# Reordered accumulation in the MoE token gather after routing, and a later slot for the gate matmuls

A Trainium2 kernel in Tile, reviewed for correctness before it was run.

## The reference

~~~python
import math
import jax, jax.numpy as jnp
from jax import lax
import numpy as np
D_MODEL = 1024
BATCH = 1
SEQ = 256
DEPTH = 2
CHUNK = 64
N_A = DEPTH // 2
N_B = DEPTH - N_A
EPS = 1e-6
POOL_WINDOWS = (2, 4, 8, 16)
N_POOL = len(POOL_WINDOWS)
POOL_GD = D_MODEL // N_POOL
N_HEADS = 8
QK_NOPE = 128
QK_ROPE = 64
V_DIM = 128
Q_RANK = 384
KV_RANK = 256
ROPE_THETA = 10000.0
ATTN_SCALE = 1.0 / math.sqrt(QK_NOPE + QK_ROPE)
Q_BLOCK = 128
N_GROUPS = 4
EXPERTS_PER_GROUP = 8
N_EXPERTS = N_GROUPS * EXPERTS_PER_GROUP
TOP_K = 2
D_EXPERT = 512
ROW_BLOCK = 256
kernel_name = "yoco_pool_mla_hier_moe"
def rms_norm(x, g):
    xf = x.astype(jnp.float32)
    y = xf * lax.rsqrt(jnp.mean(xf * xf, axis=-1, keepdims=True) + EPS)
    return (y * g.astype(jnp.float32)).astype(x.dtype)
def rope_tables(seq, dtype):
    half = QK_ROPE // 2
    inv = ROPE_THETA ** (-jnp.arange(half, dtype=jnp.float32) / half)
    ang = jnp.arange(seq, dtype=jnp.float32)[:, None] * inv[None, :]
    return jnp.cos(ang).astype(dtype), jnp.sin(ang).astype(dtype)
def apply_rope(x, cos, sin):
    half = QK_ROPE // 2
    x1, x2 = x[..., :half], x[..., half:]
    return jnp.concatenate([x1 * cos - x2 * sin, x2 * cos + x1 * sin], axis=-1)
def pool_mixer(h, w, b, scale):
    B, S, D = h.shape
    hg = h.reshape(B, S, N_POOL, POOL_GD).astype(jnp.float32)
    csum = jnp.pad(jnp.cumsum(hg, axis=1), ((0, 0), (1, 0), (0, 0), (0, 0)))
    t = jnp.arange(S)
    means = []
    for g, win in enumerate(POOL_WINDOWS):
        lo = jnp.maximum(t + 1 - win, 0)
        cnt = (t + 1 - lo).astype(jnp.float32)
        means.append((csum[:, 1:, g] - csum[:, lo, g]) / cnt[:, None])
    pooled = (jnp.stack(means, axis=2) - hg).astype(h.dtype)
    y = jnp.einsum('bsgc,gcd->bsgd', pooled, w) + b
    return y.reshape(B, S, D) * scale
def shared_kv(x, kv_in_norm, w_dkv, kv_norm, w_uk, w_uv, cos, sin):
    B, S, _ = x.shape
    hs = rms_norm(x, kv_in_norm)
    ckv = hs @ w_dkv
    c_kv = rms_norm(ckv[..., :KV_RANK], kv_norm)
    k_rope = apply_rope(ckv[..., KV_RANK:], cos, sin)
    k_nope = (c_kv @ w_uk).reshape(B, S, N_HEADS, QK_NOPE)
    v = (c_kv @ w_uv).reshape(B, S, N_HEADS, V_DIM)
    return k_nope, k_rope, v
def mla_attention(h, k_nope, k_rope, v, wq_down, q_norm, wq_up, wo, cos, sin):
    B, S, _ = h.shape
    cq = rms_norm(h @ wq_down, q_norm)
    q = (cq @ wq_up).reshape(B, S, N_HEADS, QK_NOPE + QK_ROPE)
    q_nope = q[..., :QK_NOPE]
    q_rope = apply_rope(q[..., QK_NOPE:], cos[:, None, :], sin[:, None, :])
    nb = S // Q_BLOCK
    qn_b = q_nope.reshape(B, nb, Q_BLOCK, N_HEADS, QK_NOPE).transpose(1, 0, 2, 3, 4)
    qr_b = q_rope.reshape(B, nb, Q_BLOCK, N_HEADS, QK_ROPE).transpose(1, 0, 2, 3, 4)
    k_chunk = jnp.arange(S) // CHUNK
    def attend(args):
        qn, qr, i = args
        s = (jnp.einsum('bqhd,bkhd->bhqk', qn, k_nope)
             + jnp.einsum('bqhr,bkr->bhqk', qr, k_rope)).astype(jnp.float32) * ATTN_SCALE
        q_chunk = (i * Q_BLOCK + jnp.arange(Q_BLOCK)) // CHUNK
        mask = k_chunk[None, :] <= q_chunk[:, None]
        s = jnp.where(mask[None, None], s, -jnp.inf)
        p = jax.nn.softmax(s, axis=-1).astype(v.dtype)
        return jnp.einsum('bhqk,bkhd->bqhd', p, v)
    o = lax.map(attend, (qn_b, qr_b, jnp.arange(nb)))
    o = o.transpose(1, 0, 2, 3, 4).reshape(B, S, N_HEADS * V_DIM)
    return o @ wo
def hier_moe(h, rg_w, rg_b, re_w, re_b, w_gate, w_up, w_down):
    B, S, D = h.shape
    T = B * S
    ht = h.reshape(T, D)
    gp = jax.nn.softmax((ht @ rg_w + rg_b).astype(jnp.float32), axis=-1)
    g_idx = jnp.argmax(gp, axis=-1)
    g_prob = jnp.take_along_axis(gp, g_idx[:, None], axis=-1)[:, 0]
    el = (ht @ re_w + re_b).astype(jnp.float32).reshape(T, N_GROUPS, EXPERTS_PER_GROUP)
    el = jnp.take_along_axis(el, g_idx[:, None, None], axis=1)[:, 0]
    top_p, top_i = lax.top_k(jax.nn.softmax(el, axis=-1), TOP_K)
    gates = g_prob[:, None] * top_p / jnp.sum(top_p, axis=-1, keepdims=True)
    expert_ids = (g_idx[:, None] * EXPERTS_PER_GROUP + top_i).astype(jnp.int32)
    N = T * TOP_K
    flat_e = expert_ids.reshape(N)
    flat_tok = jnp.arange(N, dtype=jnp.int32) // TOP_K
    flat_g = gates.reshape(N)
    order = jnp.argsort(flat_e, stable=True)
    sorted_e = flat_e[order]
    counts = jnp.bincount(flat_e, length=N_EXPERTS).astype(jnp.int32)
    padded = ((counts + ROW_BLOCK - 1) // ROW_BLOCK) * ROW_BLOCK
    pad_end = jnp.cumsum(padded)
    pad_start = pad_end - padded
    start = jnp.cumsum(counts) - counts
    dest = pad_start[sorted_e] + (jnp.arange(N, dtype=jnp.int32) - start[sorted_e])
    n_blocks = N // ROW_BLOCK + N_EXPERTS
    n_rows = n_blocks * ROW_BLOCK
    row_tok = jnp.zeros((n_rows,), jnp.int32).at[dest].set(flat_tok[order])
    row_w = jnp.zeros((n_rows,), jnp.float32).at[dest].set(flat_g[order])
    block_e = jnp.clip(jnp.searchsorted(pad_end, jnp.arange(n_blocks) * ROW_BLOCK, side='right'),
                       0, N_EXPERTS - 1).astype(jnp.int32)
    xb = ht[row_tok].reshape(n_blocks, ROW_BLOCK, D)
    def expert_block(args):
        xr, e = args
        return (jax.nn.silu(xr @ w_gate[e]) * (xr @ w_up[e])) @ w_down[e]
    y = lax.map(expert_block, (xb, block_e)).reshape(n_rows, D).astype(jnp.float32)
    out = jnp.zeros((T, D), jnp.float32).at[row_tok].add(y * row_w[:, None])
    return out.astype(h.dtype).reshape(B, S, D)
def setup_inputs(seed: int = 0) -> dict:
    key = jax.random.key(seed)
    ks = iter(jax.random.split(key, 32))
    f32 = jnp.float32
    def nrm(shape, fan_in):
        return jax.random.normal(next(ks), shape, f32) * (fan_in ** -0.5)
    def gain(shape):
        return 1.0 + 0.02 * jax.random.normal(next(ks), shape, f32)
    def small(shape, s=0.01):
        return s * jax.random.normal(next(ks), shape, f32)
    return {
        "x": jax.random.normal(next(ks), (BATCH, SEQ, D_MODEL), f32),
        "pool_norm": gain((N_A, D_MODEL)),
        "pool_w": nrm((N_A, N_POOL, POOL_GD, POOL_GD), POOL_GD),
        "pool_b": small((N_A, N_POOL, POOL_GD)),
        "pool_scale": gain((N_A, D_MODEL)),
        "kv_in_norm": gain((D_MODEL,)),
        "w_dkv": nrm((D_MODEL, KV_RANK + QK_ROPE), D_MODEL),
        "kv_norm": gain((KV_RANK,)),
        "w_uk": nrm((KV_RANK, N_HEADS * QK_NOPE), KV_RANK),
        "w_uv": nrm((KV_RANK, N_HEADS * V_DIM), KV_RANK),
        "attn_norm": gain((N_B, D_MODEL)),
        "wq_down": nrm((N_B, D_MODEL, Q_RANK), D_MODEL),
        "q_norm": gain((N_B, Q_RANK)),
        "wq_up": nrm((N_B, Q_RANK, N_HEADS * (QK_NOPE + QK_ROPE)), Q_RANK),
        "wo": nrm((N_B, N_HEADS * V_DIM, D_MODEL), N_HEADS * V_DIM),
        "ffn_norm": gain((DEPTH, D_MODEL)),
        "router_group_w": nrm((DEPTH, D_MODEL, N_GROUPS), D_MODEL),
        "router_group_b": small((DEPTH, N_GROUPS)),
        "router_expert_w": nrm((DEPTH, D_MODEL, N_EXPERTS), D_MODEL),
        "router_expert_b": small((DEPTH, N_EXPERTS)),
        "w_gate": nrm((DEPTH, N_EXPERTS, D_MODEL, D_EXPERT), D_MODEL),
        "w_up": nrm((DEPTH, N_EXPERTS, D_MODEL, D_EXPERT), D_MODEL),
        "w_down": nrm((DEPTH, N_EXPERTS, D_EXPERT, D_MODEL), D_EXPERT),
        "final_norm": gain((D_MODEL,)),
    }
def reference(x, pool_norm, pool_w, pool_b, pool_scale, kv_in_norm, w_dkv, kv_norm, w_uk, w_uv,
              attn_norm, wq_down, q_norm, wq_up, wo, ffn_norm, router_group_w, router_group_b,
              router_expert_w, router_expert_b, w_gate, w_up, w_down, final_norm):
    S = x.shape[1]
    cos, sin = rope_tables(S, x.dtype)
    k_nope = k_rope = v = None
    for l in range(DEPTH):
        if l < N_A:
            x = x + pool_mixer(rms_norm(x, pool_norm[l]), pool_w[l], pool_b[l], pool_scale[l])
        else:
            if l == N_A:
                k_nope, k_rope, v = shared_kv(x, kv_in_norm, w_dkv, kv_norm, w_uk, w_uv, cos, sin)
            j = l - N_A
            x = x + mla_attention(rms_norm(x, attn_norm[j]), k_nope, k_rope, v,
                                  wq_down[j], q_norm[j], wq_up[j], wo[j], cos, sin)
        x = x + hier_moe(rms_norm(x, ffn_norm[l]), router_group_w[l], router_group_b[l],
                         router_expert_w[l], router_expert_b[l], w_gate[l], w_up[l], w_down[l])
    return rms_norm(x, final_norm)
_drawn_inputs = setup_inputs
def setup_inputs(seed=0):
    import zlib
    import numpy as np
    out = dict(_drawn_inputs(seed))
    spreads = {}
    factors = {'pool_b': 3.36,
     'kv_in_norm': 6.262,
     'kv_norm': 8.0,
     'attn_norm': 5.256,
     'q_norm': 8.0,
     'router_group_b': 8.0,
     'router_expert_b': 3.828,
     'final_norm': 2.904}
    for name, (base, spread) in spreads.items():
        noise = np.random.default_rng([zlib.crc32(name.encode()), seed]).standard_normal(out[name].shape)
        drawn = base * np.exp(spread * noise) if base else spread * noise
        out[name] = __import__('jax').numpy.asarray(drawn.astype(out[name].dtype))
    for name, factor in factors.items():
        out[name] = (out[name] * factor).astype(out[name].dtype)
    return out
~~~

## The kernel before

This version passed the check below.

Parts that the change does not touch are left out, as marked.

~~~python
import math
from contextlib import ExitStack
import numpy as np
import concourse.bass as bass
import concourse.tile as tile
from concourse import mybir
from concourse.bass import ds
from concourse._compat import with_exitstack
F32 = mybir.dt.float32
BF16 = mybir.dt.bfloat16
F32R = mybir.dt.float32r
I32 = mybir.dt.int32
AF = mybir.ActivationFunctionType
OP = mybir.AluOpType
AX = mybir.AxisListType.X
P = 128
S = 256
D = 1024
DC = D // P
NH = 8
SCALE = 1.0 / math.sqrt(192.0)
EPS = 1e-6
WINDOWS = (2, 4, 8, 16)
NE = 32
CAP = 64
NPAIR = NE // 2
NQUAD = NE // 4
NB = 4
SLOTS = 22
NEG = -1e30
BIG = 1000.0
HIT = 1e30
WARM = (4, 5)
CHECK = 4
POOL_CHUNK = 0
MOE_CHUNK = (1, 1 + NPAIR * 12)
ATT_CHUNK = 1 + 2 * NPAIR * 12
NCHUNK = ATT_CHUNK + 11
C_POOLG, C_KVG, C_QG, C_CKVG, C_CQG, C_FFN, C_PB, C_PS, C_FN, C_COS, C_SIN, C_RW = \
    0, 8, 16, 24, 26, 29, 45, 53, 61, 69, 133, 197
C_END = C_RW + 2 * 288 + 4
@with_exitstack
def trunk(ctx: ExitStack, tc: tile.TileContext, x_d, w_d, small_d, rows_d, out_d):
    nc = tc.nc
    V, A, G, T = nc.vector, nc.scalar, nc.gpsimd, nc.tensor
    cst = ctx.enter_context(tc.tile_pool(name="cst", bufs=1))
    wk = ctx.enter_context(tc.tile_pool(name="wk", bufs=1))
    pp = ctx.enter_context(tc.tile_pool(name="pp", bufs=1, space=bass.MemoryType.PSUM))
    ctx.enter_context(tc.manual_schedule())
    PS_BUFS = {"g": 1, "u": 1, "t": 2, "c": 4}
    SB_BUFS = {"b4": 2, "b2": 4, "b1": 2}
    def ps(tag):
        return pp.tile([P, 512], F32, name="ps_" + tag, tag=tag, bufs=PS_BUFS[tag])
    def sb(shape, name, tag=None, bufs=1, dt=F32):
        return wk.tile(shape, dt, name=name, tag=tag or name, bufs=SB_BUFS.get(tag, bufs))
    def tokens(name, dt=F32):
        return cst.tile([P, 512], dt, name=name, tag="x", bufs=5)
# ... lines 58 to 63 left out
    xh = cst.tile([P, 2, D], F32R, name="xh")
    small = cst.tile([P, C_END], F32, name="small")
    nc.scalar.dma_start(small, small_d)
    rb = cst.tile([P, 2, 40], F32, name="rb")
    nc.scalar.dma_start(rb.rearrange("p l n -> p (l n)"),
# ... lines 69 to 78 left out
    def slot(dt=F32):
        return cst.tile([P, 2048], dt, name="slot", tag="slot", bufs=SLOTS)
    def load(n=1):
        for c in queue[:n]:
            where[c] = slot()
            if c in halved:
                for o in (0, 1024):
                    nc.sync.dma_start(where[c][:, o:o + 1024], w_d[c, :, o:o + 1024])
            else:
                nc.sync.dma_start(where[c], w_d[c])
        del queue[:n]
    def chunk(c):
        return where[c]
    def done(c, keep=False):
        del where[c]
        if keep:
            spare.append(c)
        else:
            load()
    def take(dt=F32):
# ... lines 99 to 107 left out
    dif = sb([P, P], "dif", "b1")
    G.iota(dif, pattern=[[1, P]], base=0, channel_multiplier=-1, allow_small_or_imprecise_dtypes=True)
    td = sb([P, 384], "td", "b2")
    G.iota(td[:, 0:256], pattern=[[1, 256]], base=0, channel_multiplier=-1, allow_small_or_imprecise_dtypes=True)
    G.iota(td[:, 256:384], pattern=[[1, 128]], base=0, channel_multiplier=-1, allow_small_or_imprecise_dtypes=True)
    cnt = sb([P, 16], "cnt")
    G.iota(cnt, pattern=[[1, 16]], base=1, channel_multiplier=0, allow_small_or_imprecise_dtypes=True)
    slot_no = cst.tile([P, CAP], F32, name="slot_no")
    G.iota(slot_no, pattern=[[1, CAP]], base=int(BIG), channel_multiplier=0, allow_small_or_imprecise_dtypes=True)
    half = cst.tile([P, 2], F32, name="half")
    G.memset(half, -0.5)
    ident = cst.tile([P, P], F32, name="ident")
    V.tensor_scalar(ident, dif, 0.0, None, op0=OP.is_equal)
    tri = cst.tile([P, P], BF16, name="tri")
    V.tensor_scalar(tri, dif, 0.0, None, op0=OP.is_gt)
    ones_bf = cst.tile([P, P], BF16, name="ones_bf")
    V.memset(ones_bf, 1.0)
    match = cst.tile([P, 2, 8], F32, name="match")
# ... lines 126 to 129 left out
    class Parts:
        def __init__(self, hi, lo):
            self.hi, self.lo = hi, lo
        def of(self, f):
            return Parts(f(self.hi), f(self.lo))
        def split(self, src):
            V.tensor_copy(self.hi, src)
            V.tensor_tensor(self.lo, src, self.hi.bitcast(F32), op=OP.subtract)
        def split_by(self, src, gains):
# ... lines 139 to 141 left out
            for f in n:
                V.scalar_tensor_tensor(self.lo[:, f], src[:, f], gains[:, f:f + 1], self.hi[:, f].bitcast(F32),
                                       op0=OP.mult, op1=OP.subtract)
    def product(o, a, b, start=True, stop=True):
        T.matmul(o, a.hi, b.hi, start=start, stop=False)
        T.matmul(o, a.hi, b.lo, start=False, stop=False)
        T.matmul(o, a.lo, b.hi, start=False, stop=stop)
    band = band_slot[:, 0:1536].rearrange("p (w t) -> p w t", w=4)
    rc = sb([P, 4, 16], "rc", "b1")
    ahead = sb([P, 384], "ahead", "b2")
    V.tensor_scalar(ahead, td, 0.0, BIG, op0=OP.is_lt, op1=OP.mult)
    V.tensor_add(ahead, ahead, td)
    for w, win in enumerate(WINDOWS):
        V.tensor_scalar(rc[:, w], cnt, float(win), 1.0 / win, op0=OP.min, op1=OP.mult)
        V.tensor_scalar(band[:, w], ahead, float(win), 1.0 / win, op0=OP.is_lt, op1=OP.mult)
    V.reciprocal(rc, rc)
    V.tensor_mul(band[:, :, 0:16], band[:, :, 0:16], rc)
    for o in (0, 256):
        V.tensor_sub(band[:, :, o:o + P], band[:, :, o:o + P], ident[:, None, :].to_broadcast([P, 4, P]))
    acc = sb([P, 2, 2], "acc")
    rstd = sb([P, 2], "rstd_p")
    for i, (o, n) in enumerate(((0, 256), (256, 128))):
        for hh in range(2):
            junk = sb([P, 512], "junk", "b4")
# ... lines 166 to 169 left out
    def evac(k, dst, src):
        if k % 2:
            A.copy(dst, src)
        else:
            V.tensor_copy(dst, src)
    def by_row(col, dst):
        for hh in range(2):
            p = ps("t")
            for k in range(4):
                c = col + 4 * hh + k
                T.transpose(p[:, k * P:(k + 1) * P], small[:, c:c + 1].to_broadcast([P, P]), ident)
            A.copy(dst[:, hh * 512:(hh + 1) * 512], p)
        return dst
# ... lines 183 to 185 left out
    for w in range(4):
        p = ps("c")
        for j in range(2):
            c = 2 * w + j
            T.matmul(p[:, j * 256:(j + 1) * 256], x(0, c * P, P), band[:, w, 0:256],
                     start=True, stop=False, skip_group_check=True)
            T.matmul(p[:, j * 256 + P:(j + 1) * 256], x(1, c * P, P), band[:, w, 256:384],
                     start=False, stop=True, skip_group_check=True)
        for j in range(2):
            c = 2 * w + j
            g = small[:, C_POOLG + c:C_POOLG + c + 1]
            if j:
                A.mul(pooled[:, c], p[:, j * 256:(j + 1) * 256], g)
            else:
                V.tensor_scalar(pooled[:, c], p[:, j * 256:(j + 1) * 256], g, None, op0=OP.mult)
    for l in range(2):
        w = small[:, C_RW + 288 * l:C_RW + 288 * (l + 1)].rearrange("p (k n) -> p k n", n=36)
        g = small[:, C_FFN + 8 * l:C_FFN + 8 * l + 8]
        G.tensor_tensor(w, w, g[:, :, None].to_broadcast([P, DC, 36]), op=OP.mult)
    G.memset(small[:, C_RW + 576:C_END], 0.0)
    pw = chunk(POOL_CHUNK)
    for i in range(2):
# ... lines 208 to 230 left out
        r.lg = sb([P, 2, 40], "lg")
        r.g8 = sb([P, 2, 8], "g8")
        r.e8 = sb([P, 2, 8], "e8")
        r.el = sb([P, 2, NE], "el")
        r.mb = sb([P, 2, NE], "mb", dt=BF16)
        r.gw = sb([P, 2, NE], "gw")
        r.pos = sb([P, 2, NE], "pos")
        r.acc = [[ps("c") for _ in range(2)] for _ in range(2)]
        return r
    def warm(n):
        p = ps("u")
        for _ in range(n):
            T.matmul(p, tri, tri[:, 0:1].to_broadcast([P, 512]), start=True, stop=True)
    def route_half(r, i, hh):
        if hh == 0:
            r.ss[i] = sb([P, 2], "accf", bufs=2)
            r.xT[i] = sb([P, 2, 512], "xT", "b4")
        A.activation(r.xT[i][:, hh], xs[i][hh], AF.Square, accum_out=r.ss[i][:, hh:hh + 1])
        p = ps("t")
        for k in range(4):
            kk = 4 * hh + k
            T.transpose(p[:, k * P:(k + 1) * P], x(i, kk * P, P), ident)
        V.tensor_copy(r.xT[i][:, hh], p)
    def route_block(r, i):
        l = r.l
        V.tensor_add(r.ss[i][:, 0:1], r.ss[i][:, 0:1], r.ss[i][:, 1:2])
        rsqrt(r.rstd[:, i:i + 1], r.ss[i][:, 0:1], 1.0 / D)
        p = ps("t")
        for k in range(DC):
            c = C_RW + 288 * l + 36 * k
            T.matmul(p[:, 0:40], r.xT[i][:, k // 4, k % 4 * P:(k % 4 + 1) * P], small[:, c:c + 40], start=k == 0, stop=k == DC - 1)
        for hh in range(2):
            A.mul(xh[:, i, hh * 512:(hh + 1) * 512], xs[i][hh], r.rstd[:, i:i + 1])
        for hh in range(2):
            T.matmul(r.acc[i][hh], ident, xs[i][hh], start=True, stop=False, skip_group_check=True)
        yield
        lg, g8, e8, el = r.lg[:, i], r.g8[:, i], r.e8[:, i], r.el[:, i]
        V.scalar_tensor_tensor(lg, p[:, 0:40], r.rstd[:, i:i + 1], rb[:, l], op0=OP.mult, op1=OP.add)
        V.max(g8, lg[:, 32:40])
        V.tensor_copy(match[:, 0, 0:1], g8[:, 0:1])
        t8 = sb([P, 8], "t8", bufs=2)
        V.match_replace(t8, match[:, 0], lg[:, 32:40], HIT)
        V.tensor_scalar(t8[:, 0:4], t8[:, 0:4], HIT, NEG, op0=OP.is_lt, op1=OP.mult)
        V.tensor_tensor(el.rearrange("p (g e) -> p g e", e=8), lg[:, 0:32].rearrange("p (g e) -> p g e", e=8),
                        t8[:, 0:4, None].to_broadcast([P, 4, 8]), op=OP.add)
        V.max(e8, el)
        V.tensor_copy(match[:, 1, 0:2], e8[:, 0:2])
        t32 = sb([P, NE], "t32", "row", 1)
        V.match_replace(t32, match[:, 1], el, HIT)
        V.tensor_scalar(r.mb[:, i], t32, HIT, None, op0=OP.is_ge)
        yield
    def lower_x(r, i):
        for hh in range(2):
            xx = xs[i][hh]
            xs[i][hh] = tokens("xl", F32R)
            V.scalar_tensor_tensor(xs[i][hh], xx, r.rstd[:, i:i + 1], xh[:, i, hh * 512:(hh + 1) * 512].bitcast(F32),
                                   op0=OP.mult, op1=OP.subtract)
    def gates(r, i):
        nm = sb([P, 2], "nm", bufs=2)
        V.tensor_scalar(nm[:, 0:1], r.e8[:, i, 0:1], -1.0, None, op0=OP.mult)
        V.tensor_scalar(nm[:, 1:2], r.g8[:, i, 0:1], -1.0, None, op0=OP.mult)
        ex = sb([P, NE], "ex", "row", 1)
        A.activation(ex, r.el[:, i], AF.Exp, bias=nm[:, 0:1])
        eg = sb([P, 8], "eg", bufs=2)
        sm = sb([P, 2], "smg", bufs=2)
        A.activation(eg, r.lg[:, i, 32:40], AF.Exp, bias=nm[:, 1:2], accum_out=sm[:, 0:1])
        V.scalar_tensor_tensor(ex, ex, 1.0, r.mb[:, i], op0=OP.mult, op1=OP.mult, accum_out=sm[:, 1:2])
        V.tensor_mul(sm[:, 0:1], sm[:, 0:1], sm[:, 1:2])
        V.reciprocal(sm[:, 0:1], sm[:, 0:1])
        V.tensor_scalar(r.gw[:, i], ex, sm[:, 0:1], None, op0=OP.mult)
    def route_end(r, split):
        warm(WARM[0])
        mb = r.mb
        p = ps("t")
        T.matmul(p[:, 0:NE], tri, mb[:, 0], start=True, stop=True)
        T.matmul(p[:, NE:2 * NE], ones_bf, mb[:, 0], start=True, stop=False)
        T.matmul(p[:, NE:2 * NE], tri, mb[:, 1], start=False, stop=True)
        T.matmul(p[:, 2 * NE:3 * NE], ones_bf, mb[:, 0], start=True, stop=False)
        T.matmul(p[:, 2 * NE:3 * NE], ones_bf, mb[:, 1], start=False, stop=True)
        V.scalar_tensor_tensor(r.pos, mb, BIG, p[:, 0:2 * NE].rearrange("p (i e) -> p i e", i=2),
                               op0=OP.mult, op1=OP.add)
        r.first = prepare(r, 0)
        for i in split:
            lower_x(r, i)
        warm(WARM[1])
        gather(r, r.first, 0)
        for i in split:
            gates(r, i)
        gather(r, r.first, 1)
        most = sb([P, 1], "most")
        V.tensor_reduce(most, p[:, 2 * NE:3 * NE], axis=AX, op=OP.max)
        r.flag = sb([P, 1], "flag", dt=I32)
        V.tensor_scalar(r.flag, most, float(CAP), None, op0=OP.is_gt)
        r.go = r.el
        V.scalar_tensor_tensor(r.go, r.pos, BIG + CAP, r.gw, op0=OP.is_ge, op1=OP.mult)
        nm = sb([P, 1], "silu")
        A.activation(nm, half[:, 0:1], AF.Silu)
    def prepare(r, q):
        h = Route()
        h.sel = sb([P, 2, 4 * CAP], "sel", dt=F32R)
        for i in range(2):
            V.tensor_tensor(h.sel[:, i].rearrange("p (e c) -> p e c", e=4), slot_no[:, None, :].to_broadcast([P, 4, CAP]),
                            r.pos[:, i, 4 * q:4 * q + 4, None].to_broadcast([P, 4, CAP]), op=OP.is_equal)
        h.xg = [None, None]
        return h
    def upper_x(i, a, n):
        return xh[:, i, a:a + n]
    def gather(r, h, hh):
        h.xg[hh] = sb([P, 4, 4 * CAP], "xg", "b4")
        for m in range(2):
            p = ps("t")
            for k in range(2):
                kk = 4 * hh + 2 * m + k
                o = p[:, k * 256:(k + 1) * 256]
                at = [(w, i) for w in (upper_x, x) for i in range(2)]
                for n, (w, i) in enumerate(at):
                    T.matmul(o, w(i, kk * P, P), h.sel[:, i], start=n == 0, stop=n == 3)
            c = C_FFN + 8 * r.l + 4 * hh + 2 * m
            V.tensor_tensor(h.xg[hh][:, 2 * m:2 * m + 2], p.rearrange("p (k s) -> p k s", k=2),
                            small[:, c:c + 2, None].to_broadcast([P, 2, 4 * CAP]), op=OP.mult)
    def gate_slots(r, h, q):
        p = ps("t")
        for e in range(4):
            for i in range(2):
                T.matmul(p[e % 2 * CAP:(e % 2 + 1) * CAP, e // 2:e // 2 + 1],
                         h.sel[:, i, e * CAP:(e + 1) * CAP].bitcast(F32), r.gw[:, i, 4 * q + e:4 * q + e + 1],
                         start=i == 0, stop=i == 1, skip_group_check=True)
        h.gate = sb([P, 2], "gates", bufs=2)
        A.copy(h.gate, p[:, 0:2])
    def turn_slots(h):
        p = ps("t")
        for j in range(2):
            for i in range(2):
                T.transpose(p[:, (2 * j + i) * P:(2 * j + i + 1) * P], h.sel[:, i, j * P:(j + 1) * P].bitcast(F32), ident)
        h.selT = sb([P, 2, 2, P], "selT", dt=F32R)
        A.copy(h.selT.rearrange("p j i t -> p (j i t)"), p)
    def by_expert(c, n):
        return [(f, e) for e in range(2) for f in range(n)] if c in halved else \
            [(f, e) for f in range(n) for e in range(2)]
    def experts(r, before_last, during):
        l = r.l
        nxt = r.first
        pend = None
        for q in range(NPAIR):
            base = MOE_CHUNK[l] + 12 * q
            last = q == NPAIR - 1
            j = q % 2
            if q == CHECK:
                pend()
                pend = None
                overflow(r)
            if j == 0:
                h = nxt
            s0 = 2 * j * CAP
            g, u = ps("g"), ps("u")
            for k in range(DC):
                w = chunk(base + k)
                for n, e in by_expert(base + k, 2):
                    T.matmul((g, u)[n][e * CAP:(e + 1) * CAP], h.xg[k // 4][:, k % 4, s0 + e * CAP:s0 + (e + 1) * CAP],
                             w[:, e * 1024 + n * 512:e * 1024 + n * 512 + 512], start=k == 0, stop=k == DC - 1)
                done(base + k, keep=l == 0 and (q == NPAIR - 2 or last and k == 0))
                if k == 0 and j == 0:
                    gate_slots(r, h, q // 2)
                if k == 0 and j == 1 and not last:
                    nxt = prepare(r, q // 2 + 1)
            sg = sb([P, 512], "sg", "b2")
            A.activation(sg, g, AF.Silu)
            V.scalar_tensor_tensor(sg, sg, h.gate[:, j:j + 1], u, op0=OP.mult, op1=OP.mult)
            if pend:
                pend()
            if j == 0:
                turn_slots(h)
            elif not last:
                gather(r, nxt, 0)
            pt = ps("g")
            for f in range(4):
                T.transpose(pt[:, f * P:(f + 1) * P], sg[:, f * P:(f + 1) * P], ident)
            hT = sb([P, 4, P], "hT", "b2")
            for n in range(2):
                evac(n + last, hT[:, 2 * n:2 * n + 2].rearrange("p f s -> p (f s)"), pt[:, n * 256:(n + 1) * 256])
            if j == 1 and not last:
                gather(r, nxt, 1)
            ys = []
            def scatter(c, n, ys=ys, selT=h.selT[:, j], last=last):
                for i in range(2):
                    o = r.acc[i][c // 2][:, c % 2 * 256:c % 2 * 256 + n]
                    for m, y in enumerate(ys[c]):
                        T.matmul(o, selT[:, i], y, start=False, stop=last and m == 1, skip_group_check=True)
                if last:
                    for i in range(2):
                        evac(c + i, x(i, c * 256, 256), r.acc[i][c // 2][:, c % 2 * 256:(c % 2 + 1) * 256])
            def two_parts(p, n):
                hi, lo = (sb([P, n], "y", "b2", dt=F32R) for _ in range(2))
                A.copy(hi, p)
                V.tensor_tensor(lo, p, hi.bitcast(F32), op=OP.subtract)
                return hi, lo
            if last:
                for c in range(NB):
                    w = chunk(base + 8 + c)
                    p = ps("t")
                    for f, e in by_expert(base + 8 + c, 4):
                        T.matmul(p[e * CAP:(e + 1) * CAP, 0:256], hT[:, f, e * CAP:(e + 1) * CAP],
                                 w[:, e * 1024 + f * 256:e * 1024 + f * 256 + 256], start=f == 0, stop=f == 3)
                    done(base + 8 + c)
                    ys.append(two_parts(p[:, 0:256], 256))
                    if c:
                        scatter(c - 1, 256)
                    during(c)
                scatter(NB - 1, 256)
                for c in range(NB, NB + 4):
                    during(c)
            else:
                for n in range(2):
                    p = ps("t")
                    for f in range(4):
                        w = chunk(base + 8 + 2 * n + f // 2)
                        for e in range(2):
                            o = e * 1024 + f % 2 * 512
                            T.matmul(p[e * CAP:(e + 1) * CAP], hT[:, f, e * CAP:(e + 1) * CAP], w[:, o:o + 512],
                                     start=f == 0, stop=f == 3)
                        if f % 2:
                            done(base + 8 + 2 * n + f // 2)
                            if n == 1 and f == 1:
                                scatter(0, 512)
                    ys += [two_parts(p, 512), None]
                pend = lambda scatter=scatter: scatter(2, 512)
            if q == NPAIR - 2:
                for i in range(2):
                    xs[i] = [tokens("x") for _ in range(2)]
                before_last()
    def overflow(r):
        l = r.l
        v = nc.values_load(r.flag[0:1, 0:1], min_val=0, max_val=1)
        sums, hk = (sb([P, P], n, "b1") for n in ("sums", "hk"))
        w, hs, hT = (sb([P, 512], n, "b2") for n in ("wov", "hso", "hTo"))
        gate = sb([P, 2, 1], "gate")
        g, u, pt = ps("g"), ps("u"), ps("t")
        with tc.If(v > 0):
            for last in range(2):
                with tc.For_i(last * (NPAIR - 1), NPAIR - 1 + last, 1) as q, tc.For_i(0, 2, 1) as e:
                    V.tensor_copy(gate, r.go[:, :, ds(q * 2 + e, 1)])
                    def weights(k, n):
                        G.dma_start(w, w_d[ds(MOE_CHUNK[l] + k + q * 12, 1), :, ds(e * 1024 + n * 512, 512)]
                                    .rearrange("o p n -> (o p) n"))
                    for i in range(2):
                        for k in range(DC):
                            V.tensor_tensor(sums, upper_x(i, k * P, P).bitcast(F32), x(i, k * P, P).bitcast(F32), op=OP.add)
                            T.transpose(pt[:, 0:P], sums, ident)
                            V.tensor_scalar(hk, pt[:, 0:P], small[:, C_FFN + 8 * l + k:C_FFN + 8 * l + k + 1], None,
                                            op0=OP.mult)
                            for n, p in enumerate((g, u)):
                                weights(k, n)
                                T.matmul(p, hk, w, start=k == 0, stop=k == DC - 1)
# ... lines 484 to 488 left out
                        for c in range(NB):
                            for m in range(2):
                                weights(8 + c, m)
                                for f, a, b in [(2 * m + k, c * 256, k * 256) for k in range(2)] if last else \
                                        [(c % 2 * 2 + m, c // 2 * 512, 0)]:
                                    n = 256 if last else 512
                                    T.matmul(r.acc[i][a // 512][:, a % 512:a % 512 + n], hT[:, f * P:(f + 1) * P],
                                             w[:, b:b + n], start=False, stop=False, skip_group_check=True)
    aw = [ATT_CHUNK + n for n in range(11)]
    parts = {}
    def cut(n, o, m):
        return parts[n].of(lambda w: w[:, o:o + m])
    def dkv(k):
        return cut(k // 4, k % 4 * 320, 320)
    def qdn(k):
        return cut(k // 2, 1280 + k % 2 * 384, 384) if k < 4 else cut(2, (k - 4) * 384, 384)
    def uk(f):
        return cut(3, f * 1024, 1024)
    def uv(f):
        return cut(4, f * 1024, 1024)
    def qnope(f):
        return cut(5, f * 1024, 1024) if f < 2 else cut(6, 0, 1024)
    def qrope(f):
        return cut(6, 1024 + 512 * f, 512) if f < 2 else cut(2, 1536, 512)
    def wo(h, hh):
        return cut(7 + 2 * hh + h // 4, h % 4 * 512, 512)
# ... lines 515 to 518 left out
    def upper(n, eng=A):
        parts[n] = Parts(take(F32R), take(F32R))
        for o, m, g in folds[n]:
            hi, w = parts[n].hi[:, o:o + m], chunk(aw[n])[:, o:o + m]
            if g is None:
                (A.copy if eng is A else eng.tensor_copy)(hi, w)
            else:
                A.mul(hi, w, small[:, g:g + 1])
    def lower(n, engs):
        for o, m, g in folds[n]:
            (hi, lo), w = (t[:, o:o + m] for t in (parts[n].hi, parts[n].lo)), chunk(aw[n])[:, o:o + m]
            eng = engs[o // 1024]
            if g is None:
                eng.tensor_tensor(lo, w, hi.bitcast(F32), op=OP.subtract)
            else:
                eng.scalar_tensor_tensor(lo, w, small[:, g:g + 1], hi.bitcast(F32), op0=OP.mult, op1=OP.subtract)
        done(aw[n], keep=True)
    def fold_gains():
        upper(0)
# ... lines 538 to 540 left out
    def project(c):
# ... lines 542 to 549 left out
        if 0 <= b < NB:
# ... lines 551 to 554 left out
            for j in range(2):
                for i in range(2):
                    k = 2 * b + j
                    T.transpose(p[:, (2 * i + j) * P:(2 * i + j + 1) * P], x(i, k * P, P), ident)
            att.xT.of(lambda w: w[:, :, 2 * b:2 * b + 2]).split(p.rearrange("p (i j t) -> p i j t", i=2, j=2))
            if b == NB - 1:
                att.rstd, att.r2 = sb([P, 2], "rstd_a"), sb([P, 2], "r2")
# ... lines 562 to 577 left out
        if c == NB + 2:
            att.skv = latent(ckv, 256, "kv")
            upper(6)
    def down(banks, w, n, ks):
        for k in ks:
            for i in range(2):
                product(banks[i][:, 0:n], att.xT.of(lambda t: t[:, i, k]), w(k), start=k == 0, stop=k == DC - 1)
    def latent(src, n, name, junk=None):
        ss = sb([P, 2], "ss" + name)
        for i in range(2):
            A.activation(junk[i] if junk else sb([P, n], "junk" + name, "b1"), src[i][:, 0:n], AF.Square, accum_out=ss[:, i:i + 1])
        V.tensor_mul(ss, ss, att.r2)
        rsqrt(ss, ss, 1.0 / n)
        V.tensor_mul(ss, ss, att.rstd)
        return ss
    def attention():
        cos = small[:, C_COS:C_COS + 64].rearrange("p (i r) -> p i r", i=2)
        sin = small[:, C_SIN:C_SIN + 64].rearrange("p (i r) -> p i r", i=2)
        rstd, r2 = att.rstd, att.r2
        w0, w1 = att.work
# ... lines 598 to 611 left out
        drop(4)
        cT.split_by(p.rearrange("p (f t) -> p f t", f=2), small[:, C_CKVG:C_CKVG + 2])
        lower(6, (G, V))
        kT = take().rearrange("p (h t) -> p h t", h=NH)
# ... lines 616 to 620 left out
        def turn_cq():
            for f0, nf in ((0, 2), (2, 1)):
                p = ps("t")
                for f in range(nf):
                    for i in range(2):
                        T.transpose(p[:, f * 256 + i * P:f * 256 + (i + 1) * P], cqs[i][:, (f0 + f) * P:(f0 + f + 1) * P], ident)
                cqT.of(lambda w: w[:, f0:f0 + nf]).split_by(p[:, 0:nf * 256].rearrange("p (f t) -> p f t", f=nf),
                                                            small[:, C_CQG + f0:C_CQG + f0 + nf])
        for hp in range(4):
            p = ps("c")
            for j in range(2):
                h = 2 * hp + j
                for f in range(2):
                    product(p[:, j * 256:(j + 1) * 256], uk(f).of(lambda w: w[:, h * P:(h + 1) * P]),
                            cT.of(lambda w: w[:, f]), start=f == 0, stop=f == 1)
            A.copy(kT[:, 2 * hp:2 * hp + 2].rearrange("p h t -> p (h t)"), p)
            if hp == 0:
                turn_cq()
        kr = sb([P, 2, 2, 64], "kr", "b1")
        for i in range(2):
            k1, k2 = ckv[i][:, 256:288], ckv[i][:, 288:320]
            a = sb([P, 4, 32], "ra", "b1")
            for n, (u, t) in enumerate(((k1, cos), (k2, sin), (k2, cos), (k1, sin))):
                V.scalar_tensor_tensor(a[:, n], u, rstd[:, i:i + 1], t[:, i], op0=OP.mult, op1=OP.mult)
            for c in range(2):
# ... lines 646 to 651 left out
        for i in range(2):
            p = ps("c")
            for f in range(3):
                product(p, cqT.of(lambda w: w[:, f, i * P:(i + 1) * P]), qrope(f), start=f == 0, stop=f == 2)
            p3 = p.rearrange("p (h c r) -> p h c r", h=8, c=2)
            qr = sb([P, NH, 2, 32], "qr", "b2")
            a = sb([P, 4, NH, 32], "rq", "b4")
            cb = cos[:, i, None, :].to_broadcast([P, NH, 32])
            sn = sin[:, i, None, :].to_broadcast([P, NH, 32])
            for n, (c, t) in enumerate(((0, cb), (1, sn), (1, cb), (0, sn))):
                V.tensor_tensor(a[:, n], p3[:, :, c], t, op=OP.mult)
            G.tensor_sub(qr[:, :, 0], a[:, 0], a[:, 1])
# ... lines 664 to 673 left out
        for hp in range(4):
            p = ps("c")
            for j in range(2):
                h = 2 * hp + j
                for f in range(3):
                    product(p[:, j * 256:(j + 1) * 256], qnope(f).of(lambda w: w[:, h * P:(h + 1) * P]),
                            cqT.of(lambda w: w[:, f]), start=f == 0, stop=f == 2)
            A.copy(qnT[:, 2 * hp:2 * hp + 2].rearrange("p h t -> p (h t)"), p)
        drop(4 + 1)
# ... lines 683 to 695 left out
        def head(b, n, j):
            return 2 * j + n if b == 0 else n // 2 * 4 + 2 * j + n % 2
        def scores(b, banks, ns):
            nk = (b + 1) * P
            for n in ns:
                for j in range(512 // nk):
                    at = [(head(b, n + m, j), banks[n + m][:, j * nk:(j + 1) * nk]) for m in range(2)]
                    for h, o in at:
                        T.matmul(o, qnT[:, h, b * P:(b + 1) * P], kT[:, h, 0:nk], start=True, stop=False)
                    for m, (h, o) in enumerate(at):
                        rows = slice(64 * m, 64 * m + 64)
                        T.matmul(o, qrT[rows, b, h // 2], krT[rows, 0:nk], start=False, stop=True)
        e1s = take().rearrange("p (n m) -> p n m", n=4)
        def soft(b, n, p):
# ... lines 710 to 715 left out
            V.tensor_scalar(m, m, sq[:, b:b + 1], -1.0, op0=OP.mult, op1=OP.mult)
            e = (e1s[:, n] if b else sb([P, 512], "e", "b2")).rearrange("p (h t) -> p h t", h=hb)
            sm = sb([P, hb, 1], "sm", bufs=6)
            for j in range(hb):
                A.activation(e[:, j], p3[:, j], AF.Exp, bias=m[:, j], scale=sq[:, b:b + 1], accum_out=sm[:, j])
            return e, sm
        def over(es):
            e, sm = es
            V.reciprocal(sm, sm)
            G.tensor_tensor(e, e, sm.to_broadcast(list(e.shape)), op=OP.mult)
            return e
        def turn(e, n):
# ... lines 728 to 740 left out
        def evacuate(po):
            for hh in range(2):
                oT[hh].split(po[hh].rearrange("p (h t) -> p h t", h=4))
        def out_proj(b, banks, then={}):
            for hh in range(2):
                for h in range(NH):
                    product(banks[hh], oT[h // 4].of(lambda w: w[:, h % 4]), wo(h, hh), start=h == 0, stop=h == NH - 1)
                    if b and h % 4 == 3:
                        drop(2)
                        give(2)
                    if (hh, h) in then:
                        then[hh, h]()
                xx = xs[b][hh]
                V.tensor_add(xx, xx, banks[hh])
        def values(i, hh, n):
            p = ps("t")
            for f in range(2):
                product(p, cT.of(lambda w: w[:, f, i * P:(i + 1) * P]),
                        uv(f).of(lambda w: w[:, hh * 512:(hh + 1) * 512]), start=f == 0, stop=f == 1)
            evac(n, v[:, i, hh * 512:(hh + 1) * 512], p)
        s0 = [ps("g"), ps("u")]
        scores(0, s0, (0,))
        e0 = [soft(0, n, p) for n, p in enumerate(s0)]
        s1 = [ps("c") for _ in range(4)]
        scores(1, s1, (0,))
# ... lines 766 to 784 left out
        drop(1 + 2)
        give(len(spare) - 2)
        oT = [Parts(*(sb([P, 4, P], "oT", "b2", dt=F32R) for _ in range(2))) for _ in range(2)]
        evacuate(po)
# ... lines 789 to 791 left out
        lower(10, (G, G))
        give(len(spare))
        eT = []
        out_proj(0, [ps("g"), ps("u")], {(n // 2, 4 * (n % 2) + 3): lambda n=n: eT.append(turn(e1[n][0], n)) for n in range(4)})
        po = [ps("c"), ps("c")]
        for n in range(4):
# ... lines 798 to 804 left out
        stages = route_block(r, 0)
        out_proj(1, [ps("g"), ps("u")], {(0, 0): lambda: next(stages), (0, 1): lambda: next(stages),
                                         (0, 3): lambda: lower_x(r, 0), (0, 5): lambda: gates(r, 0),
                                         (1, 2): lambda: route_half(r, 1, 0)})
        route_half(r, 1, 1)
        list(route_block(r, 1))
# ... lines 811 to 816 left out
    def finish(c):
        b = c - 1
        if 0 <= b < NB:
            for i in range(2):
                xx = x(i, b * 256, 256)
                if b == NB - 1 and i == 0:
                    junk = sb([P, 256], "junkv", "b1")
                    V.scalar_tensor_tensor(junk, xx, 1.0, xx, op0=OP.mult, op1=OP.mult, accum_out=fin.acc[:, i, b:b + 1])
                else:
                    junk = sb([P, 256], "junka", "b1")
                    A.activation(junk, xx, AF.Square, accum_out=fin.acc[:, i, b:b + 1])
# ... lines 828 to 852 left out
    for i in range(2):
        for hh in range(2):
            xx = xs[i][hh]
            if i:
                A.mul(xx, xx, rstd[:, i:i + 1])
            else:
                V.tensor_scalar(xx, xx, rstd[:, i:i + 1], None, op0=OP.mult)
            (nc.scalar if i else nc.sync).dma_start(out_d[i * P:(i + 1) * P, hh * 512:(hh + 1) * 512], xx)
def rows_by(w, n=P):
    return w.reshape(-1, n, w.shape[-1]).transpose(1, 0, 2)
def packed(v):
    w = np.empty((NCHUNK, P, 2048), np.float32)
    w[POOL_CHUNK] = rows_by(v["pool_w"][0].reshape(D, 256)).reshape(P, 2048)
    for l in range(2):
        c = w[MOE_CHUNK[l]:MOE_CHUNK[l] + NPAIR * 12].reshape(NPAIR, 12, P, 2, 2, 512)
        for n, name in enumerate(("w_gate", "w_up")):
            c[:, 0:8, :, :, n] = v[name][l].reshape(NPAIR, 2, 8, P, 512).transpose(0, 2, 3, 1, 4)
        down = v["w_down"][l]
# ... lines 871 to 889 left out
def packed_small(v):
    s = np.empty((P, C_END), np.float32)
    for c, name, n in ((C_POOLG, "pool_norm", 8), (C_KVG, "kv_in_norm", 8), (C_QG, "attn_norm", 8),
                       (C_CKVG, "kv_norm", 2), (C_CQG, "q_norm", 3), (C_FFN, "ffn_norm", 16),
                       (C_PB, "pool_b", 8), (C_PS, "pool_scale", 8), (C_FN, "final_norm", 8)):
        s[:, c:c + n] = v[name].reshape(n, P).T
# ... lines 896 to 909 left out
def kernel(**inputs):
    import concourse.bacc as bacc
    from concourse.bass_utils import run_bass_kernel_spmd
    v = {k: np.asarray(a) for k, a in inputs.items()}
    small, rows = packed_small(v)
    arrays = {"x_in": np.ascontiguousarray(v["x"].reshape(S, D)), "w_in": packed(v), "small_in": small, "rows_in": rows}
    nc = bacc.Bacc("TRN2", target_bir_lowering=False, num_devices=1, dynamic_dma_scratch_size=512)
    args = [nc.dram_tensor(n, a.shape, F32, kind="ExternalInput").ap() for n, a in arrays.items()]
    out = nc.dram_tensor("out", (S, D), F32, kind="ExternalOutput").ap()
# ... lines 919 to 923 left out
~~~

## The change

After routing, the first gather multiplies the selection matrix by the upper and lower parts of the normalised tokens. The lower parts come from `lower_x` on the Vector engine and are ready later than the upper parts. The change adds a `late` mode that opens both output banks and issues every upper-part matmul first, so that TensorE has work while `lower_x` finishes. It also moves `gate_slots` from the first to the third weight chunk of a quad, away from the start of the expert loop.

~~~diff
--- before.py
+++ after.py
@@ -312,9 +312,9 @@
         r.first = prepare(r, 0)
         for i in split:
             lower_x(r, i)
         warm(WARM[1])
-        gather(r, r.first, 0)
+        gather(r, r.first, 0, late=len(split) > 0)
         for i in split:
             gates(r, i)
         gather(r, r.first, 1)
         most = sb([P, 1], "most")
@@ -334,21 +334,24 @@
         h.xg = [None, None]
         return h
     def upper_x(i, a, n):
         return xh[:, i, a:a + n]
-    def gather(r, h, hh):
+    def gather(r, h, hh, late=False):
         h.xg[hh] = sb([P, 4, 4 * CAP], "xg", "b4")
-        for m in range(2):
-            p = ps("t")
-            for k in range(2):
-                kk = 4 * hh + 2 * m + k
-                o = p[:, k * 256:(k + 1) * 256]
-                at = [(w, i) for w in (upper_x, x) for i in range(2)]
-                for n, (w, i) in enumerate(at):
-                    T.matmul(o, w(i, kk * P, P), h.sel[:, i], start=n == 0, stop=n == 3)
-            c = C_FFN + 8 * r.l + 4 * hh + 2 * m
-            V.tensor_tensor(h.xg[hh][:, 2 * m:2 * m + 2], p.rearrange("p (k s) -> p k s", k=2),
-                            small[:, c:c + 2, None].to_broadcast([P, 2, 4 * CAP]), op=OP.mult)
+        banks = [ps("t"), ps("t")] if late else [None] * 2
+        steps = [(m, k, w) for m in range(2) for k in range(2) for w in (upper_x, x)]
+        if late:
+            steps.sort(key=lambda t: t[2] is x)
+        for m, k, w in steps:
+            banks[m] = banks[m] or ps("t")
+            kk = 4 * hh + 2 * m + k
+            for i in range(2):
+                T.matmul(banks[m][:, k * 256:(k + 1) * 256], w(i, kk * P, P), h.sel[:, i],
+                         start=w is upper_x and i == 0, stop=w is x and i == 1, skip_group_check=True)
+            if w is x and k == 1:
+                c = C_FFN + 8 * r.l + 4 * hh + 2 * m
+                V.tensor_tensor(h.xg[hh][:, 2 * m:2 * m + 2], banks[m].rearrange("p (k s) -> p k s", k=2),
+                                small[:, c:c + 2, None].to_broadcast([P, 2, 4 * CAP]), op=OP.mult)
     def gate_slots(r, h, q):
         p = ps("t")
         for e in range(4):
             for i in range(2):
@@ -388,9 +391,9 @@
                 for n, e in by_expert(base + k, 2):
                     T.matmul((g, u)[n][e * CAP:(e + 1) * CAP], h.xg[k // 4][:, k % 4, s0 + e * CAP:s0 + (e + 1) * CAP],
                              w[:, e * 1024 + n * 512:e * 1024 + n * 512 + 512], start=k == 0, stop=k == DC - 1)
                 done(base + k, keep=l == 0 and (q == NPAIR - 2 or last and k == 0))
-                if k == 0 and j == 0:
+                if k == 2 and j == 0:
                     gate_slots(r, h, q // 2)
                 if k == 0 and j == 1 and not last:
                     nxt = prepare(r, q // 2 + 1)
             sg = sb([P, 512], "sg", "b2")
~~~

## The check

The check is the build for the chip, then a run in the instruction-level simulator with its race detector on. The run must end, and the outputs must be finite and agree with the reference within bounds. The ways it can end:

A. it passes
B. a data race: two accesses to the same memory (SBUF, PSUM or DRAM) that nothing orders, a PSUM bank conflict among them
C. a semaphore race: a wait that different increments can meet, or an increment or clear that is not ordered with a wait and can change what the wait sees
D. deadlock or hang: instructions wait on each other for ever, whether the build finds the cycle, the simulator stops, or the run times out
E. NaN or inf turns up in an output or on the way
F. wrong values: finite, but they differ from the reference by more than the check allows
G. a read of memory that was never written or still holds another tile's data, or an access out of bounds
H. the build refuses the kernel: no space, an operand or instruction that the hardware rules do not allow, or a check of the builder such as low-precision accumulation
I. the chip stops the program with an error

## The review, before the run

**Default path of `gather`.** With `late=False` the step order is (m, k, upper), (m, k, lower). That gives upper i=0, i=1, lower i=0, i=1 for each 256-column half, as before. `start` falls on the first of the four and `stop` on the last. One "t" bank is open at a time and is evacuated at `k == 1`. This is safe.

**`gate_slots` at `k == 2`.** `h.gate` is first read after the k loop, in the `scalar_tensor_tensor` on `sg`. `h.sel` is replaced only by `prepare` in the following j == 1 trip. The "t" bank it takes is read by one `A.copy`. This is safe.

**Operands.** `w(i, kk * P, P)`, `h.sel[:, i]` and the gain columns from `c` keep their shapes, dtypes and indices. The "b4" tag of the `xg` tile still has four slots. The identity tests `w is x` and `w is upper_x` compare closures that keep their identity.

**Banks in late mode.** This is the place that deserves the least trust. `PS_BUFS` gives "t" two slots, and all eight PSUM banks are already allotted (1+1+2+4).
- `route_end` opens `p = ps("t")` for the position counts. Its last reader is `V.tensor_reduce(most, p[:, 2 * NE:3 * NE], ...)`, which stands after both gathers. So `p` holds one slot throughout.
- The old gather needed one more slot at a time and reused it after each evacuation.
- The late gather needs two more. `banks[0]` takes the second slot at its first write. The sorted order then issues (m=1, k=0, upper), the first write to `banks[1]`, before any lower-part matmul of m=0.

The kernel runs under `tc.manual_schedule()`, which presumably keeps each engine in code order. The cycle is then closed:
- TensorE waits at `banks[1]` for a slot.
- The slot of `banks[0]` is freed by the m=0 evacuation on VectorE, which needs lower-part matmuls queued behind the blocked one on TensorE.
- The slot of `p` is freed by `tensor_reduce`, which is queued on VectorE behind that same evacuation.

Three live tiles compete for two slots, and the build should find this. Only a scheduler free to hoist `tensor_reduce` or the m=0 lower matmuls would escape it.

The `split` arguments are in omitted lines. Layer 1 lowers only block 0 ahead of time (`lower_x(r, 0)` in `out_proj`), so `split` there probably contains 1. The new argument is pointless unless some call has a non-empty `split`.

**Accumulation bits in late mode.** If the build did succeed, a second fault remains. In bank m=0 the order is: k=0 upper with `start`, k=1 upper with `start`, k=0 lower without, k=1 lower without. The Trainium skill's page "PSUM — Partial Sum Buffer" says a starting matmul clears the written-bits of the whole 2 KiB bank on the quadrants it writes.

The k=1 start therefore clears the bits of columns 0:256. The k=0 lower i=0 matmul then overwrites the upper sum instead of adding to it. `skip_group_check=True` silences the check and does not alter the bits.

Chunks 0 and 2 of `xg[0]` would hold only the small F32R remainder. Experts 0 to 3 of that layer would lose two of eight contraction chunks, which is finite but far out of bounds. The old code completed one half before starting the next.

**Races, NaN.** Cross-engine ordering is generated from tile accesses, and the change adds no manual semaphore. Every column of both banks is written before evacuation, so neither uninitialised reads nor NaN are expected.

The build comes before the run, so the slot cycle should show first. A fix needs both parts. `most` must be reduced before the gather, to free `p`. Each bank must have a single `start`, on its first matmul only.

Chances: A 3%, B 1%, C 1%, D 56%, E 1%, F 34%, G 1%, H 3%, I 0%.

Forecast: D

## The result

The version deadlocked.

~~~text
DeadlockException: Deadlock detected!
Tile ps_t_4013 (needed by I-4018, InstMatmult from kernel.py::348) is waiting for a slot of tag 't' of pool 'pp' (bufs=2); all of that tag's slots are held by ps_t_3991, ps_t_4012.
Tile slot_4078 (needed by I-4079, InstDMACopy from kernel.py::88) is waiting for a slot of tag 'slot' (without tag= or offset=, a tile's tag is its name) of pool 'cst' (bufs=22); all of that tag's slots are held by slot_2996, slot_3028, slot_3489, slot_3491, slot_3493, slot_3495, slot_3620, slot_3622, slot_3674, slot_3676, slot_3678, slot_3698, slot_3794, slot_3796, slot_3872, slot_3874, slot_3904, slot_3906, slot_3930, slot_3932, slot_3946, slot_3948.
If the tiles on a line above must be live at the same time, raise bufs= for their tag or give some of them another tag.
  line 922, in kernel: with tile.TileContext(nc) as tc:
~~~

## The repair

A later version passed the same check. Against the failing version:

~~~diff
--- before.py
+++ after.py
@@ -304,27 +304,27 @@
         p = ps("t")
         T.matmul(p[:, 0:NE], tri, mb[:, 0], start=True, stop=True)
         T.matmul(p[:, NE:2 * NE], ones_bf, mb[:, 0], start=True, stop=False)
         T.matmul(p[:, NE:2 * NE], tri, mb[:, 1], start=False, stop=True)
         T.matmul(p[:, 2 * NE:3 * NE], ones_bf, mb[:, 0], start=True, stop=False)
         T.matmul(p[:, 2 * NE:3 * NE], ones_bf, mb[:, 1], start=False, stop=True)
         V.scalar_tensor_tensor(r.pos, mb, BIG, p[:, 0:2 * NE].rearrange("p (i e) -> p i e", i=2),
                                op0=OP.mult, op1=OP.add)
         r.first = prepare(r, 0)
+        most = sb([P, 1], "most")
+        V.tensor_reduce(most, p[:, 2 * NE:3 * NE], axis=AX, op=OP.max)
         for i in split:
             lower_x(r, i)
         warm(WARM[1])
         gather(r, r.first, 0, late=len(split) > 0)
         for i in split:
             gates(r, i)
         gather(r, r.first, 1)
-        most = sb([P, 1], "most")
-        V.tensor_reduce(most, p[:, 2 * NE:3 * NE], axis=AX, op=OP.max)
         r.flag = sb([P, 1], "flag", dt=I32)
         V.tensor_scalar(r.flag, most, float(CAP), None, op0=OP.is_gt)
         r.go = r.el
         V.scalar_tensor_tensor(r.go, r.pos, BIG + CAP, r.gw, op0=OP.is_ge, op1=OP.mult)
         nm = sb([P, 1], "silu")
         A.activation(nm, half[:, 0:1], AF.Silu)
     def prepare(r, q):
         h = Route()
         h.sel = sb([P, 2, 4 * CAP], "sel", dt=F32R)
~~~

## Which parts matter

Each of these was run through the same check:

- only the part of the repair at lines 313 to 313 (from `for i in split:`) of the failing version: deadlocked, as before

## Why

**The fault.** Three "t" tiles must be live at once, and `PS_BUFS` gives that tag two slots.

- The first tile is `p = ps("t")` in `route_end`. Its last reader in code order is `V.tensor_reduce(most, p[:, 2 * NE:3 * NE], axis=AX, op=OP.max)`, which stands after both gathers.
- The other two come from `banks = [ps("t"), ps("t")] if late else [None] * 2`. After the sort, TensorE writes both banks before it issues any lower-part matmul.

**The tool's names fit by count.** Tiles and instructions appear to share one counter.

- `ps_t_3991` is followed by five count matmuls, one instruction for `r.pos`, and three numbers for `prepare` (one tile and two comparisons).
- One `lower_x` call takes four numbers, `warm(WARM[1])` takes six, and the "xg" tile takes one. The next two numbers are 4012 and 4013.
- So `ps_t_3991` is the tile of `route_end`, `ps_t_4012` is `banks[0]` and `ps_t_4013` is `banks[1]`. There is room for exactly one block in `split`.
- Four upper matmuls of m=0 take 4014 to 4017. `I-4018` is then the fifth matmul, at m=1, k=0, upper, i=0, which is the first write to `banks[1]`.

**The cycle.**

- On TensorE, `I-4018` stands before the lower-part matmuls of m=0, and it waits for a slot.
- `banks[0]` is freed by the m=0 evacuation on VectorE. That needs the lower-part matmuls behind `I-4018`.
- `p` is freed by the `tensor_reduce`. On VectorE it stands behind that same evacuation, so it cannot run either.

Before the change, `gather` opened one bank at a time. `p` plus one bank filled the two slots exactly.

The second line of the message, `slot_4078`, reads as a consequence. Weight slots come back as later TensorE work consumes the chunks, and that work stands behind `I-4018`. The repair leaves the tag "slot" alone and passes.

**The repair.** It moves the allocation of `most` and the `tensor_reduce` ahead of `lower_x`. The last reader of `p` then stands before the gather on VectorE and reads what the count matmuls wrote, so it needs nothing queued behind `I-4018`. `p` is released and both banks fit. This cures the cycle; the late order stays in force.

Both halves of the move are needed. The run with only the insertion at line 313 deadlocked as before, because the old reduction still read `p` after the gathers and kept its slot. Deleting the old lines alone was not run; it would leave `most` undefined. The shift of `gate_slots` to `k == 2` is untouched and has no part in the fault.

**Not settled.** The repaired version still issues two starting matmuls into each late bank before the lower parts, and it passed the check. The pass alone does not settle whether in the simulator a start on one half of a bank undoes the sum in the other half, and no run tests this alone. A run with a single start per bank was not made.

## On a chip

The deadlock itself never reaches a chip, because the build raises it and no program results; this rests on the tool message. A separate matter survives the repair: by the Trainium skill's page "PSUM — Partial Sum Buffer", the k=1 start clears the written-bits of the whole bank, so on a chip the k=0 lower matmul would overwrite the upper sum, provided `start` sets the page's `first_mm` flag. That was not run on a chip.

## The review in hindsight

The forecast and the cause were right. The deciding step was to look past `gather` for the last reader of `p`, and to find it in a `tensor_reduce` "which stands after both gathers". With the two late banks that made three live tiles for two slots, and the review then placed each release behind the blocked matmul.

One claim went too far. The review stated that "a second fault remains" in the written-bits and that "A fix needs both parts". The repair moves only the reduction and its tile `most`, keeps both starts per bank, and passes. The written-bits argument follows the skill page for hardware, but it was presented as a certain failure of this check. It should have been stated as a fault to expect on the chip by that page, apart from what is needed to pass this check.

## What to carry to other kernels

When a change opens several PSUM tiles before evacuating the first, count every live tile of that tag, including one that a calling function allocated earlier and reads again later. A tile's slot lasts until its last access, so adding an earlier read frees nothing while a later one remains. For each slot holder, check whether its releasing instruction stands in engine order behind work that needs the blocked instruction.
